# A change to a kernel

A Trainium2 kernel in Tile for eight cores. Each change is traced through the code before it is run; then its result is given, and at the end why.

## The reference

~~~python
import math
import jax, jax.numpy as jnp
from jax import lax
import numpy as np
D_MODEL = 1024
BATCH = 1
SEQ = 256
DEPTH = 1
DEC_BATCH = 1
DEC_SEQ = 2048
PAST_LEN = 128
CONV_WIDTH = D_MODEL // 2
CONV_GROUPS = 8
CONV_TAPS = 3
N_HEADS = 8
QK_NOPE_DIM = 64
QK_ROPE_DIM = 32
V_HEAD_DIM = 64
ATTN_WIDTH = N_HEADS * V_HEAD_DIM
Q_LORA_RANK = 384
KV_LORA_RANK = 256
MIX_WIDTH = CONV_WIDTH + ATTN_WIDTH
ROPE_THETA = 10000.0
Q_BLOCK = 128
NORM_EPS = 1e-6
SPLIT_SIZES = (CONV_WIDTH, CONV_WIDTH, CONV_WIDTH, CONV_WIDTH,
               Q_LORA_RANK, KV_LORA_RANK, QK_ROPE_DIM, ATTN_WIDTH)
IN_WIDTH = 4 * CONV_WIDTH + Q_LORA_RANK + KV_LORA_RANK + QK_ROPE_DIM + ATTN_WIDTH
kernel_name = "hymba_shortconv_mla_sandwich_encoder"
def _rmsnorm(x, g):
    xf = x.astype(jnp.float32)
    y = xf * lax.rsqrt(jnp.mean(xf * xf, axis=-1, keepdims=True) + NORM_EPS)
    return (y * g.astype(jnp.float32)).astype(x.dtype)
def _split_points():
    pts, acc = [], 0
    for s in SPLIT_SIZES[:-1]:
        acc += s
        pts.append(acc)
    return pts
def _rope_tables(seq_len, dtype):
    freqs = 1.0 / (ROPE_THETA ** (jnp.arange(0, QK_ROPE_DIM, 2, dtype=jnp.float32) / QK_ROPE_DIM))
    ang = jnp.arange(seq_len, dtype=jnp.float32)[:, None] * freqs[None, :]
    return jnp.cos(ang).astype(dtype), jnp.sin(ang).astype(dtype)
def _apply_rope(x, cos, sin):
    x1, x2 = jnp.split(x, 2, axis=-1)
    return jnp.concatenate([x1 * cos - x2 * sin, x2 * cos + x1 * sin], axis=-1)
def _short_conv(u, w):
    up = jnp.pad(u, ((0, 0), (1, 1), (0, 0)))
    return up[:, :-2] * w[0] + up[:, 1:-1] * w[1] + up[:, 2:] * w[2]
def _attention(q, k, v):
    b, s, h, dqk = q.shape
    dv = v.shape[-1]
    nblk = s // Q_BLOCK
    scale = 1.0 / math.sqrt(dqk)
    qb = q.reshape(b, nblk, Q_BLOCK, h, dqk).transpose(1, 0, 2, 3, 4)
    def one_block(qblk):
        sc = jnp.einsum('bqhd,bkhd->bhqk', qblk, k, preferred_element_type=jnp.float32) * scale
        p = jax.nn.softmax(sc, axis=-1)
        return jnp.einsum('bhqk,bkhd->bqhd', p.astype(v.dtype), v)
    o = lax.map(one_block, qb)
    return o.transpose(1, 0, 2, 3, 4).reshape(b, s, h * dv)
def _layer(x, norm_pre, w_in, conv_w, q_norm, w_uq, kv_norm, w_ukv, w_out, norm_post):
    b, s, _ = x.shape
    hdn = _rmsnorm(x, norm_pre)
    proj = jnp.einsum('bsd,de->bse', hdn, w_in)
    u, b_gate, c_gate, z_conv, q_lat, kv_lat, k_pe, z_attn = jnp.split(proj, _split_points(), axis=-1)
    conv_out = b_gate * _short_conv(c_gate * u, conv_w) * jax.nn.silu(z_conv)
    cos, sin = _rope_tables(s, x.dtype)
    q = jnp.einsum('bsr,re->bse', _rmsnorm(q_lat, q_norm), w_uq).reshape(
        b, s, N_HEADS, QK_NOPE_DIM + QK_ROPE_DIM)
    q_nope, q_pe = jnp.split(q, [QK_NOPE_DIM], axis=-1)
    q_pe = _apply_rope(q_pe, cos[:, None, :], sin[:, None, :])
    kv = jnp.einsum('bsr,re->bse', _rmsnorm(kv_lat, kv_norm), w_ukv).reshape(
        b, s, N_HEADS, QK_NOPE_DIM + V_HEAD_DIM)
    k_nope, v = jnp.split(kv, [QK_NOPE_DIM], axis=-1)
    k_pe = _apply_rope(k_pe, cos, sin)
    k_pe = jnp.broadcast_to(k_pe[:, :, None, :], (b, s, N_HEADS, QK_ROPE_DIM))
    q_full = jnp.concatenate([q_nope, q_pe], axis=-1)
    k_full = jnp.concatenate([k_nope, k_pe], axis=-1)
    attn_out = _attention(q_full, k_full, v) * jax.nn.silu(z_attn)
    mix = jnp.concatenate([conv_out, attn_out], axis=-1)
    out = jnp.einsum('bse,ed->bsd', mix, w_out)
    return x + _rmsnorm(out, norm_post)
def setup_float32(seed: int = 0) -> dict:
    key = jax.random.key(0)
    ks = jax.random.split(key, 12)
    f32 = jnp.float32
    nrm = lambda k, shp, scale: (jax.random.normal(k, shp, f32) * scale)
    return {
        "x_prompt": nrm(ks[0], (BATCH, SEQ, D_MODEL), 1.0),
        "x_sample": nrm(ks[1], (DEC_BATCH, DEC_SEQ, D_MODEL), 1.0),
        "norm_pre": 1.0 + nrm(ks[2], (DEPTH, D_MODEL), 0.02),
        "w_in": nrm(ks[3], (DEPTH, D_MODEL, IN_WIDTH), D_MODEL ** -0.5),
        "conv_w": nrm(ks[4], (DEPTH, CONV_TAPS, CONV_WIDTH), CONV_TAPS ** -0.5),
        "q_norm": 1.0 + nrm(ks[5], (DEPTH, Q_LORA_RANK), 0.02),
        "w_uq": nrm(ks[6], (DEPTH, Q_LORA_RANK, N_HEADS * (QK_NOPE_DIM + QK_ROPE_DIM)), Q_LORA_RANK ** -0.5),
        "kv_norm": 1.0 + nrm(ks[7], (DEPTH, KV_LORA_RANK), 0.02),
        "w_ukv": nrm(ks[8], (DEPTH, KV_LORA_RANK, N_HEADS * (QK_NOPE_DIM + V_HEAD_DIM)), KV_LORA_RANK ** -0.5),
        "w_out": nrm(ks[9], (DEPTH, MIX_WIDTH, D_MODEL), MIX_WIDTH ** -0.5),
        "norm_post": 1.0 + nrm(ks[10], (DEPTH, D_MODEL), 0.02),
    }
def reference_float32(x_prompt, x_sample, norm_pre, w_in, conv_w, q_norm, w_uq, kv_norm, w_ukv, w_out, norm_post):
    y_prompt = x_prompt
    y_sample = x_sample
    for l in range(DEPTH):
        y_prompt = _layer(y_prompt, norm_pre[l], w_in[l], conv_w[l], q_norm[l], w_uq[l],
                          kv_norm[l], w_ukv[l], w_out[l], norm_post[l])
        y_sample = _layer(y_sample, norm_pre[l], w_in[l], conv_w[l], q_norm[l], w_uq[l],
                          kv_norm[l], w_ukv[l], w_out[l], norm_post[l])
    return (y_prompt, y_sample)
_drawn_inputs = setup_float32
def setup_float32(seed=0):
    import zlib
    import numpy as np
    out = dict(_drawn_inputs(seed))
    spreads = {}
    factors = {'q_norm': 8.0, 'kv_norm': 8.0, 'norm_post': 4.123}
    for name, (base, spread) in spreads.items():
        noise = np.random.default_rng([zlib.crc32(name.encode()), seed]).standard_normal(out[name].shape)
        drawn = base * np.exp(spread * noise) if base else spread * noise
        out[name] = __import__('jax').numpy.asarray(drawn.astype(out[name].dtype))
    for name, factor in factors.items():
        out[name] = (out[name] * factor).astype(out[name].dtype)
    return out
def setup_inputs():
    return {k: jnp.asarray(v).astype(jnp.bfloat16) for k, v in setup_float32(0).items()}
def reference(**inputs):
    out = reference_float32(**{k: v.astype(jnp.float32) for k, v in inputs.items()})
    return jax.tree.map(lambda v: v.astype(jnp.bfloat16), out)
~~~

## The kernel

This version passes the check below. Parts that the changes do not touch are left out, as marked.

~~~python
import math
import ml_dtypes
import numpy as np
import concourse.bass as bass
import concourse.tile as tile
from concourse.expressions_rust import smax, smin
from concourse.libnrt import PhysicalAddress, get_dma_mask_from_physical, logical_to_physical_core_id
from concourse import mybir
F32 = mybir.dt.float32
F16 = mybir.dt.float16
BF = mybir.dt.bfloat16
AF = mybir.ActivationFunctionType
ALU = mybir.AluOpType
AX = mybir.AxisListType
ENG = mybir.EngineType
D = 1024
NT = 292
NK = 290
PO = 258
H = 8
EPS = 1e-6
GROUPS = [list(range(8))]
def input_shard_spec():
    return {}
def _tables():
    inv = 1.0 / (10000.0 ** (np.arange(0, 32, 2, dtype=np.float32) / 32.0))
    tab = np.ones((8, 128, 2 * NT), np.float32)
    sel = np.zeros((8, 36, 36), np.float32)
    for r in range(8):
        pos = np.zeros(NT, np.float32)
# ... lines 31 to 38 left out
        for t in range(34):
            if 0 <= 32 * r - 1 + t < 256:
                sel[r, 32 * r - 1 + t - first, 1 + t] = 1.0
        if r < 7:
            sel[r, 34 if r == 0 else 35, 0] = 1.0
        if r > 0:
            sel[r, 35 if r == 7 else 34, 35] = 1.0
    return tab, sel.astype(ml_dtypes.bfloat16)
def kernel(tc: tile.TileContext, ins: dict, outs: list) -> None:
    nc = tc.nc
    tab_np, sel_np = _tables()
    tab_d = nc.inline_tensor(tab_np, name="rope_tab")
    sel_d = nc.inline_tensor(sel_np, name="sel")
    fold_np = np.stack([np.tile(np.eye(32), (4, 4)), np.tile(np.eye(64), (2, 2))], axis=1).astype(np.float32)
    fold_d = nc.inline_tensor(fold_np, name="fold")
# ... lines 54 to 60 left out
def _body(tc, nc, ins, outs, tab_d, sel_d, fold_d, cst, wk, ps):
    xs, xp = ins["x_sample"], ins["x_prompt"]
    w_in, w_uq, w_ukv, w_out = ins["w_in"], ins["w_uq"], ins["w_ukv"], ins["w_out"]
    y_p, y_s = outs
    state = {}
    def S(dt=F32, shape=None):
        return ps.tile(shape or [128, 512], dt, name="pS", tag="S", bufs=4)
    def Tt(dt=F32, shape=None):
        return ps.tile(shape or [128, 512], dt, name="pT", tag="T", bufs=3)
    def O():
        return ps.tile([128, 512], F32, name="pO", tag="O")
    x_sb = [cst.tile([128, D], BF, name=f"x{i}", tag=f"x{i}") for i in range(3)]
    xpo = cst.tile([128, 256], BF, name="xpo")
    gpo = cst.tile([128, 256], BF, name="gpo")
    fold = cst.tile([128, 2, 128], F32, name="fold")
    gpq = cst.tile([128, 512], BF, name="gpq")
    rows = cst.tile([25, 128], BF, name="rows")
    tab = cst.tile([128, 2 * NT], F32, name="tab")
    ident = cst.tile([128, 128], F16, name="ident")
    ident_b = cst.tile([128, 128], BF, name="ident_b")
    warm = cst.tile([128, 512], BF, name="warm", tag="cv")
    ones256 = cst.tile([128, 128], BF, name="ones256")
    ones128 = cst.tile([128, 128], BF, name="ones128")
    lnc = cst.tile([128, 1], F32, name="lnc")
    def wtile(n, name):
        return cst.tile([128, 8, n], BF, name=name, tag=name)
    wkv, wql = wtile(288, "wkv"), wtile(384, "wql")
    wza, wzc, wu, wc, wb = (wtile(512, nm) for nm in ("wza", "wzc", "wu", "wc", "wb"))
    wukv = cst.tile([128, 2, 1024], BF, name="wukv", tag="wukv")
    wuq = cst.tile([128, 3, 768], BF, name="wuq", tag="wuq")
    wo = cst.tile([128, 8, D], BF, name="wo")
    gpost = cst.tile([128, D], BF, name="gpost")
    def wload(eng, t, c0, c1):
        eng.dma_start(t[:], w_in[0, :, c0:c1].rearrange("(k p) c -> p k c", p=128))
    KT = cst.tile([97, H, NK], F16, name="KT", tag="KT")
    nc.vector.memset(warm[:], 0.0)
    nc.vector.memset(KT[96:97, :, :], 1.0)
    nc.scalar.preload_act_table_set("natural_log_exp_and_others")
    nc.gpsimd.dma_start(rows[0:8, :], ins["norm_pre"][0].rearrange("(k p) -> k p", p=128))
    nc.gpsimd.dma_start(rows[8:11, :], ins["q_norm"][0].rearrange("(k p) -> k p", p=128))
    nc.gpsimd.dma_start(rows[11:13, :], ins["kv_norm"][0].rearrange("(k p) -> k p", p=128))
    nc.gpsimd.dma_start(rows[13:25, :], ins["conv_w"][0].rearrange("t (k p) -> (t k) p", p=128))
    pid = nc.partition_id([ENG.SP])
    pid_a = nc.partition_id([ENG.Activation])
    sel = cst.tile([36, 36], BF, name="sel")
    nc.sync.dma_start(x_sb[0][:], xs[0, bass.ds(pid * 256, 128), :])
    nc.scalar.dma_start(x_sb[1][:], xs[0, bass.ds(pid_a * 256 + 128, 128), :])
    first = smin(smax(pid_a * 32 - 1, 0), 222)
    nc.scalar.dma_start(x_sb[2][0:34, :], xp[0, bass.ds(first, 34), :])
    pair = (pid_a * 256 - 1 + (pid_a == 0) * 257 - (pid_a == 7) * 257).with_bounds(min_val=0, max_val=1790)
    nc.scalar.dma_start(x_sb[2][34:36, :], xs[0, bass.ds(pair, 2, step=257), :])
    nc.sync.dma_start(sel[:], sel_d[bass.ds(pid, 1), :, :].rearrange("o p t -> (o p) t"))
    for k in (0, 4):
        nc.sync.dma_start(
            wkv[:, k : k + 4, :], w_in[0, 128 * k : 128 * k + 512, 2432:2720].rearrange("(k p) c -> p k c", p=128)
        )
    wload(nc.sync, wql, 2048, 2432)
    nc.sync.dma_start(tab[:], tab_d[bass.ds(pid, 1), :, :].rearrange("o p t -> (o p) t"))
    nc.sync.dma_start(wukv[:], w_ukv[0].rearrange("(k p) c -> p k c", p=128))
    nc.sync.dma_start(wuq[:], w_uq[0].rearrange("(k p) c -> p k c", p=128))
    for c in (0, 256):
        nc.sync.dma_start(
            wza[:, :, c : c + 256], w_in[0, :, 2720 + c : 2976 + c].rearrange("(k p) c -> p k c", p=128)
        )
    wload(nc.sync, wzc, 1536, 2048)
    nc.gpsimd.memset(ident[:], 0.0)
    nc.gpsimd.affine_select(
        out=ident[:], in_=ident[:], compare_op=ALU.not_equal, fill=1.0, base=0, pattern=[[-1, 128]], channel_multiplier=1
    )
    nc.vector.tensor_copy(ident_b[:], ident[:])
    nc.vector.memset(ones256[:], 1.0 / 256)
    nc.vector.memset(ones128[:], 1.0 / 128)
    nc.vector.memset(lnc[:], 0.5 * math.log(3.0) - 0.5 * math.log(96.0))
    V = cst.tile([128, 2, H, 65], BF, name="V")
    Vp = cst.tile([32, H, 65], BF, name="Vp")
    latkv = cst.tile([128, 2, 388], F16, name="latkv")
    sqkv = cst.tile([128, 2, NT], BF, name="sqkv")
    wkp = cst.tile([128, 8, 128], F16, name="wkp", tag="wkp")
    wk_c = cst.tile([128, 2, 512], BF, name="wk_c")
    wqn = cst.tile([128, 3, 512], BF, name="wqn", tag="wqn")
    wqp = cst.tile([128, 3, 2, 256], BF, name="wqp", tag="wqp")
    nc.vector.memset(latkv[:, :, NT:388], 0.0)
    nc.gpsimd.memset(wkp[:, :, 64:128], 0.0)
    nc.gpsimd.memset(V[:, :, :, 64:65], 1.0)
    nc.gpsimd.memset(Vp[:, :, 64:65], 1.0)
    pw = O()
    def spin(n):
        for _ in range(n):
            nc.tensor.matmul(pw[:], warm[:, 0:128], warm[:], start=True, stop=True)
    xT = cst.tile([128, 8, NT], BF, name="xT", tag="QT")
    hT = cst.tile([128, 8, NT], F16, name="hT", tag="hT")
    wkvg = cst.tile([128, 8, 288], F16, name="wkvg", tag="mixT")
    scal = cst.tile([128, 25], F32, name="scal")
    rB = cst.tile([128, NT], F16, name="rB", tag="gc")
    sq_junk = cst.tile([128, D], BF, name="sq_junk")
    sq_junk2 = cst.tile([128, D], BF, name="sq_junk2", tag="gz")
    ssb = cst.tile([128, 1], F32, name="ssb")
    ss3 = cst.tile([128, 3], F32, name="ss3")
    ss3b = cst.tile([128, 3], BF, name="ss3b")
    ln3 = cst.tile([128, 3], F32, name="ln3")
    rs3 = cst.tile([128, 3], F16, name="rs3")
    eps_id = cst.tile([128, 128], BF, name="eps_id")
    nc.gpsimd.memset(ss3[:], 1.0)
    nc.gpsimd.tensor_scalar_mul(eps_id[:], ident[:], EPS / D)
    eps_sel = cst.tile([36, 36], BF, name="eps_sel")
    sizes = (128, 128, 36)
    def x_sq(i):
        n = sizes[i]
        nc.scalar.activation(sq_junk[:n, :], x_sb[i][:n, :], AF.Square, accum_out=ss3[:n, i : i + 1])
    def x_t(i):
        n = sizes[i]
        if i == 2:
            p = S()[:, 0:288].rearrange("p (k t) -> p k t", t=36)
            for k in range(8):
                nc.tensor.matmul(
                    p[:, k, :], x_sb[i][:n, k * 128 : (k + 1) * 128], sel[:], start=True, stop=True,
                    skip_group_check=True,
                )
            return p
        p = S(BF, [128, 8, 128])
        for k in range(8):
            nc.tensor.transpose(p[:, k, 0:n], x_sb[i][:n, k * 128 : (k + 1) * 128], ident_b[:n, :n])
        for k in range(0, 8, 4 * (i + 1)):
            ks = slice(k, k + 4 * (i + 1))
            nc.vector.tensor_copy(xT[:, ks, 1 + 128 * i : 129 + 128 * i], p[:, ks, :])
    def bcast(out, col, idm, idm2, start):
        parts = ((1, 0, 128), (129, 0, 128), (257, 0, 35), (0, 35, 36))
        for i, (c, t0, t1) in enumerate(parts if start else parts[0:3]):
            i, n = min(i, 2), sizes[min(i, 2)]
            nc.tensor.matmul(
                out[:, c : c + t1 - t0], col[:n, i : i + 1].to_broadcast([n, 128]), (idm if i < 2 else idm2)[:n, t0:t1],
                start=start, stop=True, skip_group_check=True,
            )
    spin(8)
    nc.scalar.activation(sq_junk[:, 0:512], x_sb[0][:, 0:512], AF.Square, accum_out=ss3[:, 0:1])
    nc.vector.scalar_tensor_tensor(
        sq_junk2[:, 0:512], x_sb[0][:, 512:1024], 1.0, x_sb[0][:, 512:1024], ALU.mult, ALU.mult, accum_out=ssb[:]
    )
    x_t(0)
    x_sq(1)
    x_t(1)
    x_sq(2)
    pr = Tt(BF, [128, 32])
    nc.tensor.transpose(pr[:, 0:25], rows[:, :], ident_b[0:25, 0:25])
    pt = x_t(2)
    nc.vector.tensor_copy(scal[:], pr[:, 0:25])
    for k in range(8):
        nc.vector.tensor_scalar_mul(wkvg[:, k, :], wkv[:, k, :], scal[:, k : k + 1])
    nc.vector.tensor_copy(xT[:, :, 257:292], pt[:, :, 0:35])
    nc.vector.tensor_copy(xT[:, :, 0:1], pt[:, :, 35:36])
    spin(2)
    nc.gpsimd.tensor_add(ss3[:, 0:1], ss3[:, 0:1], ssb[:])
    nc.scalar.activation(ln3[:], ss3[:], AF.Ln, scale=1.0 / D, bias=EPS)
    nc.scalar.activation(rs3[:], ln3[:], AF.Exp, scale=-0.5)
    nc.gpsimd.tensor_copy(ss3b[:], ss3[:])
    nc.gpsimd.tensor_scalar_mul(eps_sel[:], sel[:], EPS / D)
    nc.gpsimd.tensor_copy(wkp[:, :, 0:32], wkvg[:, :, 256:288])
    nc.gpsimd.tensor_copy(wkp[:, :, 32:48], wkvg[:, :, 272:288])
    nc.gpsimd.tensor_copy(wkp[:, :, 48:64], wkvg[:, :, 256:272])
    for k in range(2):
        nc.gpsimd.tensor_copy(
            wk_c[:, k, :].rearrange("p (h d) -> p h d", d=64),
            wukv[:, k, :].rearrange("p (h e) -> p h e", e=128)[:, :, 0:64],
        )
    for k in range(3):
        src = wuq[:, k, :].rearrange("p (h e) -> p h e", e=96)
        pe = wqp[:, k, 0, :].rearrange("p (h e) -> p h e", e=32)
        sw = wqp[:, k, 1, :].rearrange("p (h e) -> p h e", e=32)
        nc.gpsimd.tensor_copy(pe, src[:, :, 64:96])
        nc.gpsimd.tensor_copy(sw[:, :, 0:16], src[:, :, 80:96])
        nc.gpsimd.tensor_copy(sw[:, :, 16:32], src[:, :, 64:80])
    def proj(out, w, c):
        for k in range(8):
            nc.tensor.matmul(out, w[:, k, c * 128 : (c + 1) * 128], hT[:, k, :], start=(k == 0), stop=(k == 7))
    rk = cst.tile([128, NT], F32, name="rk")
    mq = cst.tile([128, NT], F32, name="mq")
    latq = cst.tile([128, 3, NT], F16, name="latq")
    sqq = cst.tile([128, 3, NT], BF, name="sqq")
    kr = cst.tile([32, 2, NT], F32, name="kr")
    kpe = cst.tile([32, NT], F16, name="kpe")
    pkv = [S(), S()]
    def kv_mm(k, t0, t1):
        for c in range(2):
            nc.tensor.matmul(
                pkv[c][:, t0:t1], wkvg[:, k, c * 128 : (c + 1) * 128], xT[:, k, t0:t1],
                start=(k == 0), stop=(k == 7), skip_group_check=True,
            )
    for k in range(8):
        kv_mm(k, 1, 257)
        if k == 2:
            pb = Tt()
            bcast(pb, rs3, ident, sel, True)
            nc.scalar.activation(rB[:], pb[:, 0:NT], AF.Copy)
    for k in range(8):
        kv_mm(k, 257, NT)
    pkp = S()
    for k in range(8):
        nc.tensor.matmul(pkp[:, 0:NT], wkp[:, k, :], xT[:, k, :], start=(k == 0), stop=(k == 7))
    for k in range(2):
        nc.scalar.activation(sqkv[:, k, 1:NT], pkv[k][:, 1:NT], AF.Square)
    for k0 in (0, 4):
        nc.vector.tensor_tensor(
            hT[:, k0 : k0 + 4, :], xT[:, k0 : k0 + 4, :], rB[:].unsqueeze(1).to_broadcast([128, 4, NT]), ALU.mult
        )
        for k in range(k0, k0 + 4):
            if k in (2, 3, 7):
                nc.scalar.activation(hT[:, k, :], hT[:, k, :], AF.Copy, scale=scal[:, k : k + 1])
            else:
                nc.vector.tensor_scalar_mul(hT[:, k, :], hT[:, k, :], scal[:, k : k + 1])
    nc.vector.tensor_tensor(kr[:, 0, :], pkp[0:32, 0:NT], tab[0:32, 0:NT], ALU.mult)
    nc.vector.tensor_tensor(kr[:, 1, :], pkp[32:64, 0:NT], tab[32:64, NT : 2 * NT], ALU.mult)
    pss = O()
    for k in range(2):
        nc.tensor.matmul(pss[:, 1:NT], ones256[:], sqkv[:, k, 1:NT], start=(k == 0), stop=False, skip_group_check=True)
    bcast(pss, ss3b, eps_id, eps_sel, False)
    nc.scalar.activation(rk[:, 1:NT], pss[:, 1:NT], AF.Ln, bias=EPS * EPS)
    nc.scalar.activation(rk[:, 1:NT], rk[:, 1:NT], AF.Exp, scale=-0.5)
    pqs = [Tt()[:, 0:NT], Tt()[:, 0:NT]]
    for k in range(2):
        proj(pqs[k], wql, k)
        nc.scalar.activation(sqq[:, k, :], pqs[k], AF.Square)
    for k in range(2):
        nc.vector.scalar_tensor_tensor(
            latkv[:, k, 1:NT], pkv[k][:, 1:NT], scal[:, 11 + k : 12 + k], rk[:, 1:NT], ALU.mult, ALU.mult
        )
    nc.vector.tensor_tensor(kr[:, 0, :], kr[:, 0, :], kr[:, 1, :], ALU.add)
    nc.vector.tensor_tensor(kpe[:], kr[:, 0, :], rB[0:32, :], ALU.mult)
    nc.vector.tensor_copy(KT[64:96, :, :], kpe[:, 1 : 1 + NK].unsqueeze(1).to_broadcast([32, H, NK]))
    def k_up(jj):
        pk = [S(), S()]
        for j2 in range(2):
            j = 2 * jj + j2
            for k in range(2):
                nc.tensor.matmul(
                    pk[j2][:, 1:NT], wk_c[:, k, j * 128 : (j + 1) * 128], latkv[:, k, 1:NT],
                    start=(k == 0), stop=(k == 1),
                )
        for j2 in range(2):
            for e in range(2):
                dst, src = KT[0:64, 4 * jj + 2 * j2 + e, :], pk[j2][64 * e : 64 * e + 64, 1 : 1 + NK]
                if jj:
                    nc.scalar.activation(dst, src, AF.Copy)
                else:
                    nc.vector.tensor_copy(dst, src)
    def v_up(j, p):
        o = (1, 129, 259)[j]
        for k in range(2):
            nc.tensor.matmul(
                p[:, :], latkv[:, k, o : o + 128],
                wukv[:, k, :].rearrange("p (h e) -> p h e", e=128)[:, :, 64:128],
                start=(k == 0), stop=(k == 1),
            )
    k_up(0)
    k_up(1)
    KTa = cst.tile([97, 8, H, NK], F16, name="KTa")
    Va = cst.tile([128, 8, 2, H, 65], BF, name="Va")
    Vpa = cst.tile([128, 2, H, 65], BF, name="Vpa")
# ... lines 318 to 324 left out
    for k in range(3):
        src = wuq[:, k, :].rearrange("p (h e) -> p h e", e=96)
        nc.gpsimd.tensor_copy(wqn[:, k, :].rearrange("p (h d) -> p h d", d=64), src[:, :, 0:64])
    pqs.append(Tt()[:, 0:NT])
    proj(pqs[2], wql, 2)
    nc.scalar.activation(sqq[:, 2, :], pqs[2], AF.Square)
    pza = [S(), S()]
    proj(pza[0][:, 0:NT], wza, 0)
    pssq = O()
    for k in range(3):
        nc.tensor.matmul(pssq[:, 0:NT], ones128[:], sqq[:, k, :], start=(k == 0), stop=(k == 2))
    nc.scalar.activation(mq[:], pssq[:, 0:NT], AF.Ln, bias=3 * EPS)
    nc.scalar.activation(mq[:], mq[:], AF.Exp, scale=-0.5, bias=lnc[:, 0:1])
    for k in range(3):
        nc.vector.scalar_tensor_tensor(
            latq[:, k, :], pqs[k], scal[:, 8 + k : 9 + k], mq[:], ALU.mult, ALU.mult
        )
    proj(pza[1][:, 0:NT], wza, 1)
    gz = cst.tile([128, 4, NT], BF, name="gz", tag="gz")
    gc = cst.tile([128, 4, NT], BF, name="gc", tag="gc")
    for e in range(2):
        nc.scalar.activation(gz[:, e, :], pza[e][:, 0:NT], AF.Silu)
    QT = cst.tile([97, H, NK], F16, name="QT")
    rab = cst.tile([128, 2, 2, NT], F16, name="rab", tag="rab")
    ra, rb = rab[:, 0], rab[:, 1]
    mixT = cst.tile([128, 8, NK], BF, name="mixT")
    tap = cst.tile([128, 3, NK], F32, name="tap", tag="wqp")
    cu = cst.tile([128, 4, NT], BF, name="cu", tag="wkp")
    cv = cst.tile([128, 4, NK], BF, name="cv", tag="cv")
    u_sb = cst.tile([128, 4, NT], BF, name="u_sb")
    def q_pe(e, dst, t0):
        for j in range(2):
            p = S()
            for k in range(3):
                nc.tensor.matmul(
                    p[:, 0:NT], wqp[:, k, e, j * 128 : j * 128 + 128], latq[:, k, :], start=(k == 0), stop=(k == 2)
                )
            nc.vector.tensor_tensor(dst[:, j, :], p[:, 0:NT], tab[:, t0 : t0 + NT], ALU.mult)
    def q_nope(jj):
        pp = [Tt(), Tt()] if jj else [S(), S()]
        for j2 in range(2):
            j = 2 * jj + j2
            for k in range(3):
                nc.tensor.matmul(
                    pp[j2][:, 0:NT], wqn[:, k, j * 128 : j * 128 + 128], latq[:, k, :], start=(k == 0), stop=(k == 2)
                )
        for j2 in range(2):
            for e in range(2):
                dst, src = QT[0:64, 4 * jj + 2 * j2 + e, :], pp[j2][64 * e : 64 * e + 64, 1 : 1 + NK]
                if jj:
                    nc.scalar.activation(dst, src, AF.Copy)
                else:
                    nc.vector.tensor_copy(dst, src)
    def gate(w, dst, j, alloc):
        p = alloc()
        proj(p[:, 0:NT], w, j)
        nc.scalar.activation(dst[:, j, :], p[:, 0:NT], AF.Silu)
    def conv_u(j):
        p = Tt()
        proj(p[:, 0:NT], wu, j)
        nc.scalar.activation(u_sb[:, j, :], p[:, 0:NT], AF.Copy)
    def proj_mm2(out, w, c):
        for k in range(8):
            mm2(out, w[:, k, c * 128 : (c + 1) * 128], hT[:, k, :], start=(k == 0), stop=(k == 7))
    def conv_c(j):
        p = S()
        proj(p[:, 0:NT], wc, j)
        wt = [scal[:, 13 + 4 * t + j : 14 + 4 * t + j] for t in range(3)]
        nc.vector.tensor_tensor(cu[:, j, :], p[:, 0:NT], u_sb[:, j, :], ALU.mult)
        for t in range(3):
            nc.gpsimd.tensor_scalar_mul(tap[:, t, :], cu[:, j, t : t + NK], wt[t])
        nc.gpsimd.tensor_add(tap[:, 0, :], tap[:, 0, :], tap[:, 1, :])
        nc.gpsimd.tensor_add(tap[:, 0, :], tap[:, 0, :], tap[:, 2, :])
        nc.gpsimd.tensor_mul(cv[:, j, :], tap[:, 0, :], gc[:, j, 1 : 1 + NK])
    def conv_b(j):
        p = S()
        (proj if j < 2 else proj_mm2)(p[:, 0:NT], wb, j)
        nc.vector.tensor_tensor(mixT[:, j, :], p[:, 1 : 1 + NK], cv[:, j, :], ALU.mult)
    gate(wza, gz, 2, S)
    gate(wza, gz, 3, S)
    q_pe(0, ra, 0)
    q_pe(1, rb, NT)
    for h in range(H):
        sl = slice(32 * (h % 4), 32 * (h % 4) + 32)
        (nc.vector if h < 4 else nc.gpsimd).tensor_tensor(
            QT[64:96, h, :], ra[sl, h // 4, 1 : 1 + NK], rb[sl, h // 4, 1 : 1 + NK], ALU.add
        )
    pv0, pv1, pv2 = Tt(), Tt(), S()
    v_up(0, pv0)
    v_up(1, pv1)
    v_up(2, pv2)
    nc.scalar.activation(V[:, 0, :, 0:64], pv0[:, :].rearrange("p (h d) -> p h d", d=64), AF.Copy)
    nc.scalar.activation(V[:, 1, :, 0:64], pv1[:, :].rearrange("p (h d) -> p h d", d=64), AF.Copy)
    nc.vector.tensor_copy(Vp[:, :, 0:64], pv2[0:32, :].rearrange("p (h d) -> p h d", d=64))
    m = cc.remote_dma_broadcast_einops(
# ... lines 420 to 430 left out
    nc.gpsimd.memset(fold[0:1, 0, 0:1], 0.0)
    nc.sync.dma_start(fold[:], fold_d[:, :, :])
    for j in range(4):
        js = slice(256 * j, 256 * j + 256)
        nc.sync.dma_start(xpo[32 * j : 32 * j + 32, :], xp[0, bass.ds(pid * 32, 32), js])
        nc.sync.dma_start(gpo[32 * j : 32 * j + 32, :], ins["norm_post"][0][js].partition_broadcast(32))
    xq2 = cst.tile([128, 2, 512], BF, name="xq2", tag="x1")
    xq = [xq2[:, 0], xq2[:, 1]]
    for e in range(2):
        es, eq = slice(512 * e, 512 * e + 512), slice(64 * e, 64 * e + 64)
        for j in range(2):
            nc.sync.dma_start(xq[j][eq, :], xs[0, bass.ds(pid * 256 + 128 + 64 * j, 64), es])
        nc.sync.dma_start(gpq[eq, :], ins["norm_post"][0][es].partition_broadcast(64))
    cc.wait_inc(cc.sems[0], n, acquire=[KTa[:]])
    cc.wait_inc(cc.sems[1], m, acquire=[Va[:], Vpa[:]])
    gather.__exit__(None, None, None)
    q_nope(0)
    q_nope(1)
    gate(wzc, gc, 0, Tt)
    gate(wzc, gc, 1, Tt)
    n = 16
    units = [[(h, 0, 128, 0)] for h in range(H)]
# ... lines 453 to 455 left out
    att_all = cst.tile([128, 3, 512], BF, name="att_all", tag="wukv")
    att = [att_all[:, 0, 0:256], att_all[:, 0, 256:512], att_all[:, 1, 0:256], att_all[:, 1, 256:512]]
    att_p = att_all[0:32, 2]
    PTa = cst.tile([128, 2, 16, 128], BF, name="PTa", tag="wza")
    PTb = cst.tile([128, 16, 128], BF, name="PTb", tag="wql")
    PTs = [PTa[:, 0], PTa[:, 1], PTb[:]]
    PT = {}
    def mm2(out, lhsT, rhs, start=True, stop=True):
        for c in (0, 64):
            nc.tensor.matmul(
                out[c : c + 64, :], lhsT[:, c : c + 64], rhs, start=start, stop=stop,
                tile_position=(0, c), skip_group_check=True,
            )
    def s_pass(i, c):
        if c == 0:
            state[i] = wk.tile([128, 4], F32, name="nm2", bufs=6)
        nm2 = state[i]
        p = S()
        for h, q, nq, o in units[i]:
            nc.tensor.matmul(
                p[o : o + nq, :], QT[0:96, h, q : q + nq], KTa[0:96, 2 * c : 2 * c + 2, h, 0:256],
                start=True, stop=True, tile_position=(0, o), skip_group_check=True,
            )
        nc.vector.tensor_reduce(nm2[:, c : c + 1], p[:], AX.X, ALU.max, negate=True)
        if c == 3:
            nm = wk.tile([128, 1], F16, name="nm", bufs=6)
            nc.vector.tensor_reduce(nm[:], nm2[:], AX.X, ALU.min)
            state[i] = nm
    def row(i):
        h, q, nq, _ = units[i][0]
        nh = len(units[i])
        pm = Tt()[:, 0:128]
        if i < 8:
            nc.tensor.matmul(pm, state[i][:, 0:1].to_broadcast([128, 128]), ident[:], start=True, stop=True)
        else:
            nc.tensor.matmul(
                pm[64:128, :], state[i][:, 0:1].to_broadcast([128, 64]), ident[:], start=True, stop=True,
                tile_position=(0, 64), skip_group_check=True,
            )
        dst, src = QT[96:97, h : h + 2 * nh - 1 : 2, q : q + nq], pm[96:97, :].rearrange("p (h q) -> p h q", q=nq)
        if i < 14:
            nc.scalar.activation(dst, src, AF.Copy)
        else:
            nc.vector.tensor_copy(dst, src)
    def st_pass(i, c, mid=None):
        pt = PTs[i % 3]
        PT[i] = pt
        p = Tt()
        for e in range(4):
            kt = 4 * c + e
            r, hf = kt // 2, kt % 2
            for h, q, nq, o in units[i]:
                (mm2 if i >= 8 else nc.tensor.matmul)(
                    p[:, e * 128 + o : e * 128 + o + nq], KTa[0:97, r, h, hf * 128 : hf * 128 + 128],
                    QT[0:97, h, q : q + nq], start=True, stop=True,
                )
        if mid:
            mid()
        nc.scalar.activation(
            pt[:, 4 * c : 4 * c + 4, :], p[:].rearrange("p (k q) -> p k q", q=128), AF.Exp
        )
    def norm(g, ob, s0, s1):
        rc = wk.tile([128, 4], F32, name="rc")
        nc.vector.reciprocal(rc[:, s0:s1], ob[:, :, 64])
        nc.vector.tensor_tensor(
            att[g].rearrange("p (h d) -> p h d", d=64)[:, s0:s1, :],
            ob[:, :, 0:64], rc[:, s0:s1].unsqueeze(2).to_broadcast([128, s1 - s0, 64]), ALU.mult,
        )
    def pv(i, half):
# ... lines 525 to 527 left out
        if half == 0 and i == n - 1:
            state["o"] = Tt()[:, 0:65].rearrange("p (h d) -> p h d", d=65)
        ob, pt, slot = state["o"], PT[i], 0 if i == n - 1 else hh
        for kt in range(8 * half, 8 * half + 8):
            for h, q, nq, o in units[i]:
                nc.tensor.matmul(
                    ob[o : o + nq, slot, :], pt[:, kt, o : o + nq], Va[:, kt // 2, kt % 2, h, :],
                    start=(kt == 0), stop=(kt == 15), tile_position=(0, o), skip_group_check=True,
                )
        if half == 1:
# ... lines 538 to 543 left out
    def att_t(g, blocks=(0, 1)):
        pm = S(BF, [128, 2, 128])
        for e in blocks:
            if g == 0:
                nc.tensor.transpose(pm[:, e, :], att[g][:, e * 128 : (e + 1) * 128], ident_b[:])
            else:
                for c in (0, 64):
                    nc.tensor.transpose(
                        pm[c : c + 64, e, :], att[g][:, e * 128 + c : e * 128 + c + 64], ident_b[:],
                        tile_position=(0, c),
                    )
        e0, e1 = blocks[0], blocks[-1] + 1
        if g < 2:
            ms, qs, gs, src = slice(4 + 2 * g, 6 + 2 * g), slice(0, 128), slice(1, 129), pm[:]
        else:
            ms, q = slice(4 + 2 * e0, 4 + 2 * e1), 128 + 64 * (g - 2)
            qs, gs = slice(q, q + 64), slice(q + 1, q + 65)
            src = pm[:, e0:e1, :].rearrange("p e (x q) -> p (e x) q", q=64)
        nc.vector.tensor_tensor(
            mixT[:, ms, qs], src, gz[:, ms.start - 4 : ms.stop - 4, gs], ALU.mult
        )
    KTp = cst.tile([97, 2, H, 128], F16, name="KTp", tag="wuq")
# ... lines 566 to 571 left out
    def p_s():
        p = S()[:]
        for h in range(H):
            nc.tensor.matmul(
                p[(h % 4) * 32 : (h % 4) * 32 + 32, (h // 4) * 256 : (h // 4) * 256 + 256],
                QT[0:96, h, PO : PO + 32], KTa[0:96, :, h, PO : PO + 32],
                start=True, stop=True, tile_position=(0, (h % 4) * 32), skip_group_check=True,
            )
        nm = cst.tile([128, 2], F16, name="nmp")
        nc.vector.tensor_reduce(nm[:], p.rearrange("p (g k) -> p g k", g=2), AX.X, ALU.max, negate=True)
        pst["nm"] = nm
    def p_row():
        pm = Tt()
        for g in range(2):
            nc.tensor.matmul(
                pm[:, g * 128 : g * 128 + 128], pst["nm"][:, g : g + 1].to_broadcast([128, 128]), ident[:],
                start=True, stop=True,
            )
        nc.scalar.activation(
            QT[96:97, :, PO : PO + 32], pm[96:97, 0:256].rearrange("p (h q) -> p h q", q=32), AF.Copy
        )
    def p_st():
        p = Tt()
        for a in range(2):
            for h in range(H):
                i = a * 8 + h
                nc.tensor.matmul(
                    p[:, i * 32 : i * 32 + 32], KTp[0:97, a, h, :],
                    QT[0:97, h, PO : PO + 32], start=True, stop=True,
                )
        ptp = cst.tile([128, 16, 32], BF, name="ptp")
        nc.scalar.activation(ptp[:], p[:].rearrange("p (k q) -> p k q", q=32), AF.Exp)
        pst["pt"] = ptp
    def p_pv():
        pp = [S(), S()]
        for h in range(H):
            for a in range(2):
                nc.tensor.matmul(
                    pp[h // 4][0:32, (h % 4) * 65 : (h % 4) * 65 + 65], pst["pt"][:, a * 8 + h, :],
                    Vpa[:, a, h, :], start=(a == 0), stop=(a == 1),
                )
        rc = cst.tile([32, 2, 4], F32, name="rcp")
        for g in range(2):
            ov = pp[g][0:32, 0:260].rearrange("p (h d) -> p h d", d=65)
            nc.vector.reciprocal(rc[:, g, :], ov[:, :, 64])
            nc.vector.tensor_tensor(
                att_p[:, g * 256 : g * 256 + 256].rearrange("p (h d) -> p h d", d=64),
                ov[:, :, 0:64], rc[:, g, :].unsqueeze(2).to_broadcast([32, 4, 64]), ALU.mult,
            )
    def p_t():
        pm = S(BF, [128, 4, 32])
        for c in range(4):
            nc.tensor.transpose(pm[:, c, :], att_p[:, c * 128 : (c + 1) * 128], ident_b[0:32, 0:32])
        nc.vector.tensor_tensor(
            mixT[:, 4:8, PO : PO + 32], pm[:], gz[:, :, PO + 1 : PO + 33], ALU.mult
        )
    Y0 = [cst.tile([128, 512], BF, name=f"Y0{e}", tag=f"y{e}0") for e in range(2)]
    Yq = [cst.tile([128, 512], BF, name=f"Yq{e}", tag=f"yq{e}") for e in range(2)]
    Y2 = cst.tile([128, 256], BF, name="Y2", tag="y20")
    Ya0 = [cst.tile([128, 8, 512], BF, name=f"Ya0{e}", tag=("wu", "wc")[e]) for e in range(2)]
    Yaq = [cst.tile([128, 8, 512], BF, name=f"Yaq{e}", tag=("wb", "wzc")[e]) for e in range(2)]
    Ya2 = cst.tile([128, 7, 256], BF, name="Ya2", tag="wkv")
    yt = [cst.tile([128, D], BF, name=f"yt{i}", tag=("wqn", "wqp", "rab")[i]) for i in range(3)]
    out0 = cst.tile([128, 2, 512], F32, name="out0", tag="hT")
    ss0 = []
    def out_mm(e):
        p = S()
        for k in range(8):
            mm2(p, mixT[:, k, 0:128], wo[:, k, e * 512 : e * 512 + 512], start=(k == 0), stop=(k == 7))
        nc.vector.tensor_copy(out0[:, e, :], p[:])
    def out_sq(e):
        ss0.append(wk.tile([128, 1], F32, name=f"sso{e}"))
        nc.scalar.activation(
            sq_junk[:, e * 512 : e * 512 + 512], out0[:, e, :], AF.Square, scale=D**-0.5, accum_out=ss0[e][:]
        )
    def out_bias():
        pst["bias"] = wk.tile([128, 1], F32, name="bias")
        nc.vector.tensor_scalar_add(pst["bias"][:], ss0[0][:], EPS)
    def out_norm():
        bias = pst["bias"]
        lnv = wk.tile([128, 1], F32, name="lnv")
        rstd = wk.tile([128, 1], F32, name="rstd")
        nc.scalar.activation(lnv[:], ss0[1][:], AF.Ln, bias=bias[:, 0:1])
        nc.scalar.activation(rstd[:], lnv[:], AF.Exp, scale=-0.5)
        pst["rstd0"] = rstd
    def out_y(e):
        t, es = yt[0][:, e * 512 : e * 512 + 512], slice(e * 512, e * 512 + 512)
        nc.vector.scalar_tensor_tensor(t, out0[:, e, :], pst["rstd0"][:, 0:1], gpost[:, es], ALU.mult, ALU.mult)
        nc.vector.tensor_tensor(Y0[e][:], t, x_sb[0][:, es], ALU.add)
    pq = {}
    halves = [((0, 512),), ((0, 256), (256, 512))]
    def q_mm(j, ks):
        if j not in pq:
            pq[j] = [S()[:, 0 : c1 - c0] for c0, c1 in halves[j]]
        for p, (c0, c1) in zip(pq[j], halves[j]):
            for k in ks:
                for e in range(2):
                    nc.tensor.matmul(
                        p[64 * e : 64 * e + 64, :], mixT[:, k, 128 + 64 * j : 192 + 64 * j],
                        wo[:, k, e * 512 + c0 : e * 512 + c1],
                        start=(k == 0), stop=(k == 7), tile_position=(0, 64 * e), skip_group_check=True,
                    )
    def q_sq(j):
        ss = wk.tile([128, 2], F32, name="ssq")
        for c, (c0, c1) in enumerate(halves[j]):
            nc.scalar.activation(
                sq_junk[:, c0:c1], pq[j][c], AF.Square, scale=D**-0.5, accum_out=ss[:, c : c + 1]
            )
        pst["ssq"] = ss
    def q_rstd(j):
        pf = S()
        n = len(halves[j])
        for c in range(n):
            mm2(pf[:, 0:1], fold[:, 1, :], pst["ssq"][:, c : c + 1], start=(c == 0), stop=(c == n - 1))
        lnv = wk.tile([128, 1], F32, name="lnv")
        rstd = wk.tile([128, 1], F32, name="rstd")
        nc.scalar.activation(lnv[:], pf[:, 0:1], AF.Ln, bias=EPS)
        nc.scalar.activation(rstd[:], lnv[:], AF.Exp, scale=-0.5)
        pst["rstd"] = rstd
    def q_y(j, steps=(0, 1)):
        rstd = pst["rstd"]
        for c, (c0, c1) in enumerate(halves[j]):
            t, cs = yt[1][:, 512 * j + c0 : 512 * j + c1], slice(c0, c1)
            if 0 in steps:
                if c == 0:
                    nc.vector.scalar_tensor_tensor(t, pq[j][c], rstd[:, 0:1], gpq[:, cs], ALU.mult, ALU.mult)
                else:
                    nc.scalar.activation(t, pq[j][c], AF.Copy, scale=rstd[:, 0:1])
                    nc.vector.tensor_tensor(t, t, gpq[:, cs], ALU.mult)
            if 1 in steps:
                nc.vector.tensor_tensor(Yq[j][:, cs], t, xq[j][:, cs], ALU.add)
    def p_out():
        p = S()[:, 0:256]
        for k in range(8):
            for j in range(4):
                nc.tensor.matmul(
                    p[32 * j : 32 * j + 32, :], mixT[:, k, PO : PO + 32], wo[:, k, 256 * j : 256 * j + 256],
                    start=(k == 0), stop=(k == 7), tile_position=(0, 32 * j), skip_group_check=True,
                )
        ss = wk.tile([128, 1], F32, name="sso0")
        nc.scalar.activation(sq_junk[:, 0:256], p, AF.Square, scale=D**-0.5, accum_out=ss[:])
        pst["po"], pst["ss"] = p, ss
    def p_norm():
        pf = Tt()
        nc.tensor.matmul(pf[:, 0:1], fold[:, 0, :], pst["ss"][:], start=True, stop=True)
        lnv = wk.tile([128, 1], F32, name="lnv")
        rstd = wk.tile([128, 1], F32, name="rstd")
        nc.scalar.activation(lnv[:], pf[:, 0:1], AF.Ln, bias=EPS)
        nc.scalar.activation(rstd[:], lnv[:], AF.Exp, scale=-0.5)
        t = yt[2][:, 0:256]
        nc.vector.scalar_tensor_tensor(t, pst["po"], rstd[:, 0:1], gpo[:], ALU.mult, ALU.mult)
        nc.vector.tensor_tensor(Y2[:], t, xpo[:], ALU.add)
# ... lines 724 to 728 left out
        def at(j):
            for f in late.get((i, j), ()):
                f()
        def ahead(c):
            if i + 3 < n:
                s_pass(i + 3, c)
# ... lines 735 to 862 left out
~~~

## The check

Each version is built for the chip and then run in the instruction-level simulator with its race detector on. The run must end, and the outputs must be finite and agree with the reference within bounds. A version can fail by a data race, a semaphore race, a deadlock, NaN or inf, wrong values, a read of memory that it has not written, or a refusal by the build. The simulator fills memory that was never written with NaN and refuses most reads of bytes that still belong to an earlier tile. Tile gives a tile its slot at its first write; tiles of one tag take their slots in the order in which the code first writes them, while other ready work may be reordered; a deadlock over slots is found when the kernel is built.

## Change 1, to the kernel above

~~~diff
--- before.py
+++ after.py
@@ -100,20 +100,22 @@
     nc.gpsimd.dma_start(rows[8:11, :], ins["q_norm"][0].rearrange("(k p) -> k p", p=128))
     nc.gpsimd.dma_start(rows[11:13, :], ins["kv_norm"][0].rearrange("(k p) -> k p", p=128))
     nc.gpsimd.dma_start(rows[13:25, :], ins["conv_w"][0].rearrange("t (k p) -> (t k) p", p=128))
+    def wkv_load(k0, k1):
+        nc.sync.dma_start(
+            wkv[:, k0:k1, :], w_in[0, 128 * k0 : 128 * k1, 2432:2720].rearrange("(k p) c -> p k c", p=128)
+        )
+    wkv_load(0, 6)
     pid = nc.partition_id([ENG.SP])
     pid_a = nc.partition_id([ENG.Activation])
     sel = cst.tile([36, 36], BF, name="sel")
-    nc.sync.dma_start(x_sb[0][:], xs[0, bass.ds(pid * 256, 128), :])
-    nc.scalar.dma_start(x_sb[1][:], xs[0, bass.ds(pid_a * 256 + 128, 128), :])
+    nc.scalar.dma_start(x_sb[0][:], xs[0, bass.ds(pid_a * 256, 128), :])
+    nc.sync.dma_start(x_sb[1][:], xs[0, bass.ds(pid * 256 + 128, 128), :])
     first = smin(smax(pid_a * 32 - 1, 0), 222)
     nc.scalar.dma_start(x_sb[2][0:34, :], xp[0, bass.ds(first, 34), :])
     pair = (pid_a * 256 - 1 + (pid_a == 0) * 257 - (pid_a == 7) * 257).with_bounds(min_val=0, max_val=1790)
     nc.scalar.dma_start(x_sb[2][34:36, :], xs[0, bass.ds(pair, 2, step=257), :])
     nc.sync.dma_start(sel[:], sel_d[bass.ds(pid, 1), :, :].rearrange("o p t -> (o p) t"))
-    for k in (0, 4):
-        nc.sync.dma_start(
-            wkv[:, k : k + 4, :], w_in[0, 128 * k : 128 * k + 512, 2432:2720].rearrange("(k p) c -> p k c", p=128)
-        )
+    wkv_load(6, 8)
     wload(nc.sync, wql, 2048, 2432)
     nc.sync.dma_start(tab[:], tab_d[bass.ds(pid, 1), :, :].rearrange("o p t -> (o p) t"))
     nc.sync.dma_start(wukv[:], w_ukv[0].rearrange("(k p) c -> p k c", p=128))
@@ -153,8 +155,6 @@
     scal = cst.tile([128, 25], F32, name="scal")
     rB = cst.tile([128, NT], F16, name="rB", tag="gc")
     sq_junk = cst.tile([128, D], BF, name="sq_junk")
-    sq_junk2 = cst.tile([128, D], BF, name="sq_junk2", tag="gz")
-    ssb = cst.tile([128, 1], F32, name="ssb")
     ss3 = cst.tile([128, 3], F32, name="ss3")
     ss3b = cst.tile([128, 3], BF, name="ss3b")
     ln3 = cst.tile([128, 3], F32, name="ln3")
@@ -183,35 +183,41 @@
         for k in range(0, 8, 4 * (i + 1)):
             ks = slice(k, k + 4 * (i + 1))
             nc.vector.tensor_copy(xT[:, ks, 1 + 128 * i : 129 + 128 * i], p[:, ks, :])
-    def bcast(out, col, idm, idm2, start):
+    def bcast(out, col, idm, idm2, start, p0=0, p1=4):
         parts = ((1, 0, 128), (129, 0, 128), (257, 0, 35), (0, 35, 36))
-        for i, (c, t0, t1) in enumerate(parts if start else parts[0:3]):
+        for i, (c, t0, t1) in list(enumerate(parts))[p0:p1]:
             i, n = min(i, 2), sizes[min(i, 2)]
             nc.tensor.matmul(
                 out[:, c : c + t1 - t0], col[:n, i : i + 1].to_broadcast([n, 128]), (idm if i < 2 else idm2)[:n, t0:t1],
                 start=start, stop=True, skip_group_check=True,
             )
-    spin(8)
-    nc.scalar.activation(sq_junk[:, 0:512], x_sb[0][:, 0:512], AF.Square, accum_out=ss3[:, 0:1])
-    nc.vector.scalar_tensor_tensor(
-        sq_junk2[:, 0:512], x_sb[0][:, 512:1024], 1.0, x_sb[0][:, 512:1024], ALU.mult, ALU.mult, accum_out=ssb[:]
-    )
+    def x_rstd(cs):
+        nc.scalar.activation(ln3[:, cs], ss3[:, cs], AF.Ln, scale=1.0 / D, bias=EPS)
+        nc.scalar.activation(rs3[:, cs], ln3[:, cs], AF.Exp, scale=-0.5)
+    def w_fold(k):
+        nc.vector.tensor_scalar_mul(wkvg[:, k, :], wkv[:, k, :], scal[:, k : k + 1])
+    spin(6)
+    pr8 = Tt(BF, [128, 32])
+    nc.tensor.transpose(pr8[:, 0:8], rows[0:8, :], ident_b[0:8, 0:8])
+    spin(1)
+    nc.vector.tensor_copy(scal[:, 0:8], pr8[:, 0:8])
+    for k in range(6):
+        w_fold(k)
+    x_sq(0)
     x_t(0)
     x_sq(1)
     x_t(1)
-    x_sq(2)
+    x_rstd(slice(0, 2))
+    pt = x_t(2)
     pr = Tt(BF, [128, 32])
     nc.tensor.transpose(pr[:, 0:25], rows[:, :], ident_b[0:25, 0:25])
-    pt = x_t(2)
-    nc.vector.tensor_copy(scal[:], pr[:, 0:25])
-    for k in range(8):
-        nc.vector.tensor_scalar_mul(wkvg[:, k, :], wkv[:, k, :], scal[:, k : k + 1])
+    x_sq(2)
+    x_rstd(slice(2, 3))
+    for k in (6, 7):
+        w_fold(k)
     nc.vector.tensor_copy(xT[:, :, 257:292], pt[:, :, 0:35])
     nc.vector.tensor_copy(xT[:, :, 0:1], pt[:, :, 35:36])
-    spin(2)
-    nc.gpsimd.tensor_add(ss3[:, 0:1], ss3[:, 0:1], ssb[:])
-    nc.scalar.activation(ln3[:], ss3[:], AF.Ln, scale=1.0 / D, bias=EPS)
-    nc.scalar.activation(rs3[:], ln3[:], AF.Exp, scale=-0.5)
+    nc.vector.tensor_copy(scal[:, 8:25], pr[:, 8:25])
     nc.gpsimd.tensor_copy(ss3b[:], ss3[:])
     nc.gpsimd.tensor_scalar_mul(eps_sel[:], sel[:], EPS / D)
     nc.gpsimd.tensor_copy(wkp[:, :, 0:32], wkvg[:, :, 256:288])
@@ -245,28 +251,41 @@
                 pkv[c][:, t0:t1], wkvg[:, k, c * 128 : (c + 1) * 128], xT[:, k, t0:t1],
                 start=(k == 0), stop=(k == 7), skip_group_check=True,
             )
-    for k in range(8):
-        kv_mm(k, 1, 257)
-        if k == 2:
-            pb = Tt()
-            bcast(pb, rs3, ident, sel, True)
-            nc.scalar.activation(rB[:], pb[:, 0:NT], AF.Copy)
+    for k in range(6):
+        kv_mm(k, 1, 129)
+    pb = Tt()
+    bcast(pb, rs3, ident, sel, True, 0, 2)
+    nc.vector.tensor_copy(rB[:, 1:257], pb[:, 1:257])
+    for k in range(6):
+        kv_mm(k, 129, 257)
+    for k in (6, 7):
+        kv_mm(k, 1, 129)
+        kv_mm(k, 129, 257)
     for k in range(8):
         kv_mm(k, 257, NT)
+    pb2 = Tt()
+    bcast(pb2, rs3, ident, sel, True, 2, 4)
+    nc.scalar.activation(rB[:, 257:NT], pb2[:, 257:NT], AF.Copy)
+    nc.scalar.activation(rB[:, 0:1], pb2[:, 0:1], AF.Copy)
+    def x_norm(k0, k1, t0, t1):
+        nc.vector.tensor_tensor(
+            hT[:, k0:k1, t0:t1], xT[:, k0:k1, t0:t1], rB[:, t0:t1].unsqueeze(1).to_broadcast([128, k1 - k0, t1 - t0]),
+            ALU.mult,
+        )
+    x_norm(0, 4, 1, 257)
+    x_norm(4, 8, 1, 257)
+    x_norm(0, 8, 257, NT)
+    x_norm(0, 8, 0, 1)
     pkp = S()
     for k in range(8):
         nc.tensor.matmul(pkp[:, 0:NT], wkp[:, k, :], xT[:, k, :], start=(k == 0), stop=(k == 7))
     for k in range(2):
         nc.scalar.activation(sqkv[:, k, 1:NT], pkv[k][:, 1:NT], AF.Square)
-    for k0 in (0, 4):
-        nc.vector.tensor_tensor(
-            hT[:, k0 : k0 + 4, :], xT[:, k0 : k0 + 4, :], rB[:].unsqueeze(1).to_broadcast([128, 4, NT]), ALU.mult
-        )
-        for k in range(k0, k0 + 4):
-            if k in (2, 3, 7):
-                nc.scalar.activation(hT[:, k, :], hT[:, k, :], AF.Copy, scale=scal[:, k : k + 1])
-            else:
-                nc.vector.tensor_scalar_mul(hT[:, k, :], hT[:, k, :], scal[:, k : k + 1])
+    for k in range(8):
+        if k in (2, 3, 7):
+            nc.scalar.activation(hT[:, k, :], hT[:, k, :], AF.Copy, scale=scal[:, k : k + 1])
+        else:
+            nc.vector.tensor_scalar_mul(hT[:, k, :], hT[:, k, :], scal[:, k : k + 1])
     nc.vector.tensor_tensor(kr[:, 0, :], pkp[0:32, 0:NT], tab[0:32, 0:NT], ALU.mult)
     nc.vector.tensor_tensor(kr[:, 1, :], pkp[32:64, 0:NT], tab[32:64, NT : 2 * NT], ALU.mult)
     pss = O()
~~~

### Trace

1. The diff, hunk by hunk.
 - Loads: `wkv` now comes as k 0..5 and k 6..7. `x_sb[0]` moves to the scalar queue and `x_sb[1]` to the sync queue. `wkv_load(0, 6)` precedes `pid`.
 - `sq_junk2` (tag "gz") and `ssb` are removed.
 - `bcast` takes a part range `p0, p1`, default 0..4, so `start=False` now also runs part 3.
 - New `x_rstd` and `w_fold`. A second transpose tile `pr8` (tag T) fills `scal[:, 0:8]`; `pr` now fills only `scal[:, 8:25]`. `x_sq(0)` covers all of `x_sb[0]`.
 - `kv_mm` is split into columns 1:129 and 129:257 in a new order. `pb` and `pb2` (tag T) replace one `pb`. `rB` is filled in three pieces, and `hT` is produced in four pieces by `x_norm`.

2. Loads. `wkv[:, 0:6, :]` reads rows 0..767 of `w_in`, and `wkv[:, 6:8, :]` reads rows 768..1023, both at columns 2432:2720. Together these are the same 8 x 128 rows as before. `x_sb[0]` starts at `pid_a * 256` on the Activation queue, and `x_sb[1]` at `pid * 256 + 128` on SP; each register belongs to its issuing engine. All bytes get a writer.

3. Statistics. Does any column of `ss3` lack a writer? `nc.gpsimd.memset(ss3[:], 1.0)` fills it, and `x_sq(0)`, `x_sq(1)`, `x_sq(2)` give columns 0, 1 and 2 (36 rows). `x_sq(0)` squares all 1024 columns, so the removed `ssb` and its `tensor_add` have no remaining reader. `x_rstd(slice(0, 2))` follows `x_sq(1)` and `x_rstd(slice(2, 3))` follows `x_sq(2)`. `ss3b` is copied from the complete `ss3`. Covered.

4. `scal`. `pr8` transposes `rows[0:8, :]` (8 partitions starting at 0) against `ident_b[0:8, 0:8]`, giving `[128, 8]` in bf16, the dtype of its input. `nc.vector.tensor_copy(scal[:, 0:8], pr8[:, 0:8])` precedes `w_fold(0)`. Folds 0..5 use columns 0..5 and folds 6, 7 use columns 6, 7. Columns 8:25 come from `pr` before `scal[:, 11 + k ...]` is read in `latkv`. Every read finds its writer.

5. Slots of tag T (3). First writes run `pr8`, `pr`, `pb`, `pb2`, `pqs[0]`, `pqs[1]`. `pb2` needs `pr8` released, and its only reader is the early `scal[:, 0:8]` copy. `pqs[0]` needs `pr`, read by the `scal[:, 8:25]` copy, which depends on nothing in `pqs`. `pqs[1]` needs `pb`, read by the `rB[:, 1:257]` copy. No cycle.

6. Slots of tag S (4). The order is `x_t(0)`, `x_t(1)`, `pt`, `pkv[0]`, `pkv[1]`, `pkp`. `pkv[1]` waits for the `xT` copies out of `x_t(0)`, and `pkp` for those of `x_t(1)`. Those DVE copies stand behind six folds that need only `wkv` and `pr8`. No cycle here either.

7. `rB` and `hT`. `pb` takes parts 0 and 1 (columns 1:129, 129:257); `pb2` takes parts 2 and 3 (257:292 and 0:1), with `i` clamped to 2, `n = 36`, and `sel`. `rB` gets 1:257, 257:292 and 0:1. `x_norm` writes `hT` for k 0..7 over 1:257, 257:292 and 0:1. All 292 columns are written before the in-place scaling by `scal`. The DVE product reads SBUF only, and the copy reads one PSUM operand; both are legal.

8. `bcast(pss, ss3b, eps_id, eps_sel, False)` now writes `pss[:, 0:1]` too. Does that spoil anything? The `k == 0` matmul into `pss[:, 1:NT]` cleared the bits of the whole bank, so column 0 is overwritten. `rk` reads `pss[:, 1:NT]` only, so column 0 has no reader. Harmless.

9. `kv_mm`, bank by bank. `pkv[c]` is `[128, 512]` F32, 2048 bytes per partition: exactly one bank. The call passes `start=(k == 0), stop=(k == 7), skip_group_check=True`. The order for c = 0 is:
 - columns 1:129, k = 0 (start), then k = 1..5: these columns hold the partial sum of k 0..5, bits set;
 - columns 129:257, k = 0 (start), then k = 1..5, into the same bank;
 - k = 6 on 1:129, k = 6 on 129:257, then k = 7 on each;
 - columns 257:292, k = 0..7.

 Is the group on 1:129 still open when the group on 129:257 starts? Yes: its k = 6 and k = 7 are still to come. The PSUM page of the Trainium skill states that a first matmul clears the written-bits of the whole 2 KiB bank over the quadrants it writes, whichever columns it names, and that a later matmul without that flag overwrites where the bit is clear. Both groups write M = 128, hence all four quadrants.

10. Values that follow. `kv_mm(0, 129, 257)` with start clears the bits of columns 1:129 and leaves their data. `kv_mm(6, 1, 129)` has start False, finds the bits clear, and overwrites the sum of k 0..5 with the k = 6 product alone. `kv_mm(7, 1, 129)` then adds k = 7. Columns 1:129 of `pkv[0]` end with 256 of the 1024 model dimensions. The same happens for c = 1 in its own bank. Columns 129:257 are whole, because no start comes between their k = 0 and k = 7. The start at 257 clears bits after both groups have finished and destroys no data.

11. Could order rescue this? Writes into one bank by TensorE keep queue order, and the code order has the second start before k = 6 of the first group. The earlier code ran k 0..7 on 1:257 as a single group before starting 257:292, so no group was open at a second start. The `pb` matmuls interleaved here use another bank. `skip_group_check=True` leaves no group check on the overlapping groups.

12. Does the error reach the outputs? `pkv[k][:, 1:NT]` feeds `sqkv` and then `rk`, and feeds `latkv`, which gives `KT` (`k_up`) and V (`v_up(0)` reads latkv columns 1..128). So 128 of each core's 256 sample tokens carry latents from a quarter of the contraction. The normalisation rescales them but cannot restore their direction. `kv_norm` is scaled by 8, so scores and values shift strongly in attention. All values stay finite: the squared mean is positive and `EPS` terms are added.

13. Weighing. The remaining places (loads, slots, `scal`, `rB`, `hT`, `pss` column 0) close. The lost accumulation of step 10 follows from the printed code order. It raises no error, and no race or unwritten read precedes it. The left-out lines do not touch `pkv`. The forecast is finite but wrong values in the sample output, from half of the keys and values.

Verdict before the run: it gives wrong values (chance of passing: 3 in 100).

### Result

The version gave wrong values.

~~~text
AssertionError: relative error 1.050409e+00 > 2e-2
assert 1.0504086259449044 < 0.02
~~~

## Trying a fix

Steps 9 and 10 found it: the 1.050409e+00 against 2e-2 is the sum lost when `kv_mm(0, 129, 257)` starts inside the bank where columns 1:129 are open. Each bank of `pkv` needs one start, on its first matmul; later groups then overwrite clear bits.

~~~diff
--- before.py
+++ after.py
@@ -250,5 +250,5 @@
             nc.tensor.matmul(
                 pkv[c][:, t0:t1], wkvg[:, k, c * 128 : (c + 1) * 128], xT[:, k, t0:t1],
-                start=(k == 0), stop=(k == 7), skip_group_check=True,
+                start=(k == 0 and t0 == 1), stop=(k == 7), skip_group_check=True,
             )
     for k in range(6):
~~~

The start on 1:129 clears the whole bank, so the k = 0 products on 129:257 and 257:292 overwrite and the later ones add; all three groups keep eight products. The columns are disjoint and the slots unchanged. The repair needs the k = 0 matmul on 1:129 to stay first in the queue. A smaller numerical fault that the large error hid is possible but none is visible in the printed lines. Chance of passing: 88 in 100.

The patched version passed the check.

The run confirms the patch: it cures the fault in the simulator and was not run on a chip. It keeps the change's split loops and order, and adds no order. "Each bank of `pkv` needs one start" is too strong: the kernel before the change starts on 1:257 and on 257:292, one group closed before the next. The patch gives up the separate starts, so the first matmul on 1:129 must stay first in each bank.

## Why change 1 failed

The PSUM page of the Trainium skill gives the deciding rule: a first matmul clears the written-bits, not the data, of the whole 2 KiB bank over the quadrants it writes, and a later matmul without the flag overwrites where the bit is clear. Before the change, `kv_mm(k, 1, 257)` was one group, finished before the next start. The page reports this clearing as measured on trn2, without an error, so a chip would be harmed too.

The trace in hindsight. The forecast was right. Step 9 decided it by asking whether the group on 1:129 was still open at the next start; step 10 worked out the loss. The slot turns in steps 5 and 6, the three pieces of `rB` and the four of `hT` recount correctly.

Step 12's "shift strongly" was an estimate of size; the error of 1.05 against 0.02 agrees with it, but the message does not show scores or values. Step 13's "in the sample output" follows from the columns but is not shown by the message. Step 11's remark on `skip_group_check=True` rested on the argument's name. The patched version keeps the column 0 write of step 8, with no reader, and the early loads, so its pass supports closing those doubts in the simulator.

To carry over. When a matmul loop is split into column ranges of one PSUM bank and reordered, list the matmuls in issue order and check that no start falls in that bank, on the same quadrants, between another range's first and last matmul.
